# A change to a kernel

A Trainium2 kernel in raw Bass. Each change is traced through the code before it is run; then its result is given, and at the end why.

## The inputs

From the reference program:

~~~python
D_MODEL = 1024
BATCH = 1
SEQ = 256
DEPTH = 2
N_DIFF_HEADS = 8
DIFF_HEAD_DIM = D_MODEL // N_DIFF_HEADS // 2
ROPE_THETA = 10000.0
Q_BLOCK = 128
D_RNN = D_MODEL
N_LRU_BLOCKS = 8
LRU_BLOCK = D_RNN // N_LRU_BLOCKS
CONV_WIDTH = 4
LRU_C = 8.0
D_FF = 2816
N_EXPERTS = 8
TOP_K = 2
D_FF_EXPERT = 3584
EXPERT_BLOCK = 256
D_PLE = 256
NORM_EPS = 1e-6
SUBLN_EPS = 1e-5
kernel_name = 'hybrid_diffattn_rglru_moe'
~~~

The reference program's inputs, by name, type and shape:

~~~text
x: float32 [1, 256, 1024]
p: float32 [2, 1, 256, 256]
ln_mix: float32 [2, 1024]
ln_ffn: float32 [2, 1024]
ln_ple: float32 [2, 1024]
ln_final: float32 [1024]
ple_w_proj: float32 [2, 256, 1024]
ple_w_gate: float32 [2, 1024, 1024]
attn_wq: float32 [1, 1024, 1024]
attn_wk: float32 [1, 1024, 1024]
attn_wv: float32 [1, 1024, 1024]
attn_wo: float32 [1, 1024, 1024]
attn_lambda_q1: float32 [1, 64]
attn_lambda_k1: float32 [1, 64]
attn_lambda_q2: float32 [1, 64]
attn_lambda_k2: float32 [1, 64]
attn_subln: float32 [1, 128]
ffn_w_gate: float32 [1, 1024, 2816]
ffn_w_up: float32 [1, 1024, 2816]
ffn_w_down: float32 [1, 2816, 1024]
lru_w_in_x: float32 [1, 1024, 1024]
lru_w_in_y: float32 [1, 1024, 1024]
lru_conv_w: float32 [1, 4, 1024]
lru_conv_b: float32 [1, 1024]
lru_gate_a_w: float32 [1, 8, 128, 128]
lru_gate_a_b: float32 [1, 1024]
lru_gate_x_w: float32 [1, 8, 128, 128]
lru_gate_x_b: float32 [1, 1024]
lru_lambda: float32 [1, 1024]
lru_w_out: float32 [1, 1024, 1024]
moe_w_router: float32 [1, 1024, 8]
moe_w_gate: float32 [1, 8, 1024, 3584]
moe_w_up: float32 [1, 8, 1024, 3584]
moe_w_down: float32 [1, 8, 3584, 1024]
~~~

## The kernel

This version passes the check below. Parts that the changes do not touch are left out, as marked.

~~~python
import math
from contextlib import ExitStack
import numpy as np
import concourse.bass as bass
from concourse import mybir
F32 = mybir.dt.float32
F32R = mybir.dt.float32r
I32 = mybir.dt.int32
ALU = mybir.AluOpType
ACT = mybir.ActivationFunctionType
AX = mybir.AxisListType
P = 128
SEQ = 256
TB = SEQ // P
D = 1024
KD = D // P
BANK = 512
H = 8
HD = D // H // 2
FF = 2816
E = 8
FE = 3584
DP = 256
KP = DP // P
CONV = 4
EPS = 1e-6
SUB_EPS = 1e-5
LAMBDA_INIT = 0.8 - 0.6 * math.exp(-0.3 * 0)
NEG = -1e30
SLOTS = 7
SLOT = 4096
UNIT = 2048
HI_RING = 3
LO_RING = 2
CHUNK = 512
EXTRA = 3
ITEMS = E + EXTRA
def plan():
    order = [(n, 2) for n in ("k0", "k1", "q0", "q1", "v0")] + [None, None, ("v1", 2), ("o0", 2), ("o1", 2)]
    steps = -(-FF // CHUNK)
    for j in range(steps):
        n = 2 if (j + 1) * CHUNK <= FF else 1
        order += [(f"g{j}", n), (f"u{j}", n)]
        if j:
            order.append((f"d{j - 1}", 2))
    order.append((f"d{steps - 1}", n))
    order += [("pp", 1), ("pg0", 2), ("pg1", 2), None]
    order += [("x0", 2), ("x1", 2), None, ("ga0", 1), ("y0", 2), ("ga1", 1), ("y1", 2), ("ro0", 2), ("ro1", 2), None]
    return order
def moe_plan():
    steps = FE // CHUNK
    names = []
    for j in range(steps):
        names += [f"g{j}", f"u{j}"] + ([f"d{j - 1}"] if j else [])
    return names + [f"d{steps - 1}"]
def build(nc, x, p, ln_mix, ln_ffn, ln_ple, ln_final, ple_w_proj, ple_w_gate,
# ... lines 57 to 84 left out
    SHIFT = position % SLOTS
    assert SHIFT == 0
    MOE = moe_plan()
    G_ITEM, U_ITEM = len(MOE), 2 * len(MOE)
# ... lines 89 to 92 left out
    LAND_ITEM = 16 * (G_ITEM // SLOTS)
    moe_unit_abs = {n: [U0 + u for u in us] for n, us in moe_unit.items()}
    POST = ["pp", "pg0", "pg1"]
# ... lines 96 to 98 left out
    def columns(w, n0, n):
        return w[:, n0:n0 + n].rearrange("(k p) n -> p k n", p=P)
    def rows(w, r0, n):
        return w[r0:r0 + n, :].rearrange("(k p) n -> p k n", p=P)
# ... lines 103 to 111 left out
    FSTEPS = -(-FF // CHUNK)
# ... lines 113 to 117 left out
    with ExitStack() as ctx:
        def sb(name, shape, dt=F32):
            return ctx.enter_context(nc.sbuf_tensor(name, shape, dt))
        def sem(name):
            return ctx.enter_context(nc.semaphore(name))
# ... lines 123 to 127 left out
        xh = sb("xh", [P, KD, SEQ], F32R)
        xl = sb("xl", [P, KD, SEQ], F32R)
# ... lines 130 to 136 left out
        N_ROWS = 3 * 2 * KD + (CONV + 4) * KD + 1
# ... lines 138 to 160 left out
        ps = ctx.enter_context(nc.psum_tensor("ps", [P, 8, BANK], F32))
        def col(which, k):
            return prm[:, which * KD + k:which * KD + k + 1]
        MIX, FFN, PLE, CW, CB, BA, BX, LAM = 0, 2, 4, 6, 10, 11, 12, 13
        SUB = prm[:, N_ROWS - 1:N_ROWS]
# ... lines 166 to 184 left out
        XPW = SEQ + CONV - 1
# ... lines 186 to 190 left out
        lru_h = raw[:, SLOTS - 1, 0:2048].rearrange("p (k t) -> p k t", k=KD)
# ... lines 192 to 194 left out
        lru_y = [u_half[0], four(xn[:, 1, :])]
# ... lines 196 to 228 left out
        sig_ready, tanh_ready, sqrt_ready, scan_read, scan_ready, gelu_ready, z_ready, zh_ready, zl_ready = map(sem, (
            "sig_ready", "tanh_ready", "sqrt_ready", "scan_read", "scan_ready", "gelu_ready", "z_ready", "zh_ready", "zl_ready"))
# ... lines 231 to 238 left out
        def _(sp):
# ... lines 240 to 291 left out
            for i, name in enumerate(POST):
# ... lines 293 to 296 left out
                else:
                    src = columns(ple_w_gate[1], int(name[2]) * CHUNK, CHUNK)
                dst = raw[:, s, 0:src.shape[1] * src.shape[2]].rearrange("p (k n) -> p k n", k=src.shape[1])
                sp.dma_start(dst, src).then_inc(landed[s], 16)
# ... lines 301 to 306 left out
        def _(pool):
            pool.memset(ident[:], 0.0).then_inc(zeroed, 1)
            pool.memset(mask[:], 0.0).then_inc(zeroed, 1)
            pool.memset(tri[:], 1.0).then_inc(zeroed, 1)
            pool.memset(ones[:], 1.0).then_inc(consts, 1)
            pool.wait_ge(zeroed, 3)
            pool.affine_select(out=ident[:], in_=ident[:], compare_op=ALU.not_equal, fill=1.0, base=0,
                               pattern=[[-1, P]], channel_multiplier=1).then_inc(consts, 1)
            pool.affine_select(out=mask[:], in_=mask[:], compare_op=ALU.is_ge, fill=NEG, base=0,
                               pattern=[[-1, P]], channel_multiplier=1).then_inc(consts, 1)
            pool.affine_select(out=tri[:], in_=tri[:], compare_op=ALU.is_ge, fill=0.0, base=-1,
                               pattern=[[1, P]], channel_multiplier=-1).then_inc(consts, 1)
            pool.iota(iota_row[:], [[1, P]], base=0, channel_multiplier=0,
                      allow_small_or_imprecise_dtypes=True).then_inc(consts, 1)
            pool.iota(rev[:], [[0, TB], [-1, E]], base=E, channel_multiplier=0,
                      allow_small_or_imprecise_dtypes=True).then_inc(consts, 1)
            for i, w in enumerate((attn_lambda_q1, attn_lambda_q2, attn_lambda_k1, attn_lambda_k2)):
                pool.dma_start(lam_in[:, i, :], w).then_inc(lam_landed, 16)
            pool.dma_start(rw[:], moe_w_router[0].rearrange("(k p) e -> p k e", p=P)).then_inc(rw_in, 16)
            for n in range(4):
                if n:
                    pool.wait_ge(rot_psum, n)
                for t in range(TB):
                    pool.wait_ge(rot_parts, TB * n + t + 1)
                    pool.tensor_tensor(rot[:, t, :], rot_a[:, t, :], rot_b[:, t, :], ALU.add).then_inc(rot_ready, 1)
            pool.wait_ge(res_added, 12)
            pool.memset(xp[:, :, 0:CONV - 1], 0.0).then_inc(xp_zero, 1)
            for c in range(2):
                pool.wait_ge(sig_ready, c + 1)
                pool.wait_ge(conv_ready, c + 1)
                pool.tensor_tensor(lru_iu[c], lru_i[c], u_half[c], ALU.mult).then_inc(scan_read, 1)
                pool.wait_ge(scan_ready, c + 1)
                pool.wait_ge(gelu_ready, c + 1)
                z = lru_h[:, 4 * c:4 * c + 4, :]
                pool.tensor_tensor(z, z, lru_y[c], ALU.mult).then_inc(z_ready, 1)
        @block.tensor
        def _(pe):
            def bank(b, c0=0, n=BANK):
                return ps[:, b, c0:c0 + n]
            def hi(u, off, n):
                return w_hi[:, (u % HI_RING), off:off + n]
            def lo(u, off, n):
                return w_lo[:, (u % LO_RING), off:off + n]
            def project(us, base, kind, width, a_hi, a_lo, tbs, banks, k_total, first=True, last=True, fresh=None,
                        halfway=None):
                per = k_total // len(us)
                for i, u in enumerate(us):
                    pieces = []
                    for kk in range(per):
                        k = i * per + kk
                        if kind == "columns":
                            pieces.append((k, 0, kk * width, width))
                        else:
                            pieces += [(k, n, kk * D + n * BANK, BANK) for n in range(2)]
                    pe.wait_ge(hi_done, base + (u + 1))
                    for t in range(tbs):
                        for k, n, off, w in pieces:
                            if fresh is not None and t == 0 and k % 2 == 0:
                                pe.wait_ge(fresh[0], fresh[2] + k // 2 + 1)
                                pe.wait_ge(fresh[1], fresh[2] + k // 2 + 1)
                            b = bank(banks[t][n], 0, w)
                            pe.matmul(b, a_hi[:, k, t * P:(t + 1) * P], hi(u, off, w), start=(first and k == 0), stop=False,
                                      skip_group_check=True)
                            pe.matmul(b, a_lo[:, k, t * P:(t + 1) * P], hi(u, off, w), start=False, stop=False,
                                      skip_group_check=True)
                    pe.wait_ge(lo_done, base + (u + 1))
                    for t in range(tbs):
                        for k, n, off, w in pieces:
                            mm = pe.matmul(bank(banks[t][n], 0, w), a_hi[:, k, t * P:(t + 1) * P], lo(u, off, w),
                                           start=False, stop=(last and k == k_total - 1), skip_group_check=True)
                    mm.then_inc(unit_used, 1)
                    if halfway and i == 0:
                        halfway()
            def turn(src, ready, b0, done, halves=(0, 1)):
                for half in halves:
                    ready(half)
                    for k in range(4 * half, 4 * half + 4):
                        for t in range(TB):
                            tr = pe.transpose(bank(b0 + k // 2, (k % 2) * SEQ + t * P, P), src[:, t, k * P:(k + 1) * P], ident[:])
                        if k % 2:
                            tr.then_inc(done, 1)
            def added(count):
                return lambda half: pe.wait_ge(res_added, count + TB * (half + 1))
            def normed(n):
                return xh_ready, xl_ready, 4 * n
            def gated_ffn(steps, us_of, base, a_hi, a_lo, th, tl, hid_at, tbs, pairs, acc, done, width, fresh=None):
                for j in range(steps):
                    w = width[j]
# ... lines 395 to 398 left out
                    project(us_of[f"g{j}"], base, "columns", w, a_hi, a_lo, tbs, g_banks, KD,
                            fresh=None if j else fresh)
                    if j or not isinstance(done, int) or done:
                        pe.wait_ge(hTh_ready, tbs * j + done)
                        pe.wait_ge(hTl_ready, tbs * j + done)
                    project(us_of[f"u{j}"], base, "columns", w, a_hi, a_lo, tbs, u_banks, KD)
                    if j:
                        down(j - 1, us_of, base, th, tl, tbs, acc, steps, width)
                    for t in range(tbs):
                        pe.wait_ge(hid_ready, tbs * j + (t + 1) + done)
                        for c in range(w // P):
                            tr = pe.transpose(bank(g_banks[t][0], c * P, P), hid_at(t)[:, c * P:(c + 1) * P], ident[:])
                        tr.then_inc(hT_psum, 1)
            def down(j, us_of, base, th, tl, tbs, acc, steps, width):
                project(us_of[f"d{j}"], base, "rows", D, th, tl, tbs, acc, width[j] // P,
                        first=(j == 0), last=(j == steps - 1))
            def transposed_project(name, banks, fresh=None):
                for i, u in enumerate(unit_of[name]):
                    pe.wait_ge(hi_done, u + 1)
                    for c in range(4):
                        for kk in range(4):
                            k = 4 * i + kk
                            if fresh is not None and c == 0 and k % 2 == 0:
                                pe.wait_ge(fresh[0], fresh[2] + k // 2 + 1)
                                pe.wait_ge(fresh[1], fresh[2] + k // 2 + 1)
                            w = hi(u, kk * CHUNK + c * P, P)
                            pe.matmul(bank(banks[c], 0, SEQ), w, xh[:, k, :], start=(k == 0), stop=False,
                                      skip_group_check=True)
                            pe.matmul(bank(banks[c], 0, SEQ), w, xl[:, k, :], start=False, stop=False,
                                      skip_group_check=True)
                    pe.wait_ge(lo_done, u + 1)
                    for c in range(4):
                        for kk in range(4):
                            k = 4 * i + kk
                            mm = pe.matmul(bank(banks[c], 0, SEQ), lo(u, kk * CHUNK + c * P, P), xh[:, k, :],
                                           start=False, stop=(k == KD - 1), skip_group_check=True)
                    mm.then_inc(unit_used, 1)
            def turn_embedding(layer, b):
                pe.wait_ge(p_landed, 16 * (layer + 1))
                for k in range(KP):
                    for t in range(TB):
                        tr = pe.transpose(bank(b, k * SEQ + t * P, P), p_in[layer][:, t, k * P:(k + 1) * P], ident[:])
                tr.then_inc(pT_psum, 1)
            def embedding(layer, us_of, base, norm, ready):
                pe.wait_ge(pTh_ready, layer + 1)
                pe.wait_ge(pTl_ready, layer + 1)
                project(us_of["pp"], base, "rows", D, pTh[layer], pTl[layer], TB, [[0, 1], [2, 3]], KP)
                turn(res, ready, 4, xT_psum)
                for c in range(2):
                    project(us_of[f"pg{c}"], base, "columns", BANK, xh, xl, TB, [[4 + 2 * c], [5 + 2 * c]], KD,
                            fresh=None if c else normed(norm))
            pe.wait_ge(consts, 6)
            pe.wait_ge(x_in, 16)
            pe.wait_ge(x_in1, 16)
            turn(res, lambda half: None, 0, xT_psum)
            pe.wait_ge(rows_landed, 16 * 9)
            pe.transpose(bank(7, 0, N_ROWS), rows_in[0:N_ROWS, :], ident[0:N_ROWS, 0:N_ROWS]).then_inc(prm_psum, 1)
            def rot_transposes(n, banks):
                pe.wait_ge(rot_ready, TB * (n + 1))
                for t in range(TB):
                    for c in range(4):
                        tr = pe.transpose(bank(banks[c // 2], (c % 2) * SEQ + t * P, P), rot[:, t, c * P:(c + 1) * P], ident[:])
                tr.then_inc(rot_psum, 1)
            def attn_project(us, banks, fresh=None, halfway=None):
                project(us, 0, "columns", BANK, xh, xl, TB, [[banks[0]], [banks[1]]], KD, fresh=fresh, halfway=halfway)
            attn_project(unit_of["k0"], (4, 5), fresh=normed(0))
            pe.wait_ge(prm_ready, 1)
            attn_project(unit_of["k1"], (6, 7))
# ... lines 467 to 474 left out
            def scores(n):
# ... lines 476 to 481 left out
                for m in range(2):
                    for i in range(nh):
                        mm = pe.matmul(bank(2 * (n % 2) + m, i * keys, keys),
                                       qT[m * HD:(m + 1) * HD, h0 + i, qb * P:(qb + 1) * P],
                                       kT[m * HD:(m + 1) * HD, h0 + i, 0:keys], start=True, stop=True)
                mm.then_inc(scored, 1)
            def weights_times_values(n):
                qb, h0, nh = tiles[n]
# ... lines 490 to 492 left out
                for i in range(nh):
                    for kb in range(qb + 1):
                        c = i * (qb + 1) + kb
                        tr = pe.transpose(bank(4 + n % 2, c * P, P), sc_sb[n % 2][:, 0, c * P:(c + 1) * P], ident[:])
                tr.then_inc(wT_psum, 1)
                pe.wait_ge(wT_ready, n + 1)
                if n == 2:
                    pe.wait_ge(o_copied, 1)
                for i in range(nh):
                    h = h0 + i
                    for kb in range(qb + 1):
                        c = i * (qb + 1) + kb
                        mm = pe.matmul(bank(6 + h // 4, (h % 4) * P, P), wT[n % 2][:, c * P:(c + 1) * P],
                                       v_sb[:, kb, h * P:(h + 1) * P], start=(kb == 0), stop=(kb == qb))
                mm.then_inc(pv_done, 1)
            scores(0)
            scores(1)
            pe.wait_ge(qk_ready, 2)
            pe.wait_ge(lam_ready, 1)
            pe.matmul(bank(6, 0, 1), ones[0:1, :], lam_t[0:1, 4:5], start=True, stop=True).then_inc(lam_psum, 1)
            pe.wait_ge(nlam_ready, 1)
            attn_project(unit_of["v1"], (6, 7))
# ... lines 515 to 518 left out
            pe.wait_ge(masked, len(tiles))
            pe.wait_ge(o_ready, TB)
            turn(xn, lambda half: None, 0, oT_psum)
            attn_project(unit_of["o0"], (4, 5), fresh=(oh_ready, ol_ready, 0))
            attn_project(unit_of["o1"], (6, 7), halfway=lambda: turn(res, added(0), 0, xT_psum, (0,)))
            turn(res, added(0), 0, xT_psum, (1,))
            dense_acc = [[4, 6], [5, 7]]
            gated_ffn(FSTEPS, unit_of, 0, xh, xl, hTh, hTl, lambda t: hid[:, t, :], TB,
                      ((0, 1), (2, 3)), dense_acc, 0, fwidth, fresh=normed(1))
            turn_embedding(0, 0)
            pe.wait_ge(hTh_ready, TB * FSTEPS)
            pe.wait_ge(hTl_ready, TB * FSTEPS)
            down(FSTEPS - 1, unit_of, 0, hTh, hTl, TB, dense_acc, FSTEPS, fwidth)
            embedding(0, unit_of, 0, 2, added(4))
            turn(xn, lambda half: pe.wait_ge(xn_ready, TB * (half + 1)), 4, xT_psum)
            transposed_project("x0", (0, 1, 2, 3), fresh=normed(3))
            transposed_project("x1", (4, 5, 6, 7))
            def lru_gates(c):
                u = unit_of[f"ga{c}"][0]
                pe.wait_ge(uh_ready, c + 1)
                pe.wait_ge(hi_done, u + 1)
                pe.wait_ge(ul_ready, c + 1)
                pe.wait_ge(lo_done, u + 1)
                if c:
                    pe.wait_ge(sig_ready, 1)
                for b in range(4):
                    for g in range(2):
                        o = bank(b, g * SEQ, SEQ)
                        w = g * BANK + b * P
                        pe.matmul(o, hi(u, w, P), uh[:, b, :], start=True, stop=False)
                        pe.matmul(o, hi(u, w, P), ul[:, b, :], start=False, stop=False)
                        mm = pe.matmul(o, lo(u, w, P), uh[:, b, :], start=False, stop=True)
                mm.then_inc(unit_used, 1)
            lru_gates(0)
            pe.wait_ge(xp_ready, 2)
            transposed_project("y0", (4, 5, 6, 7))
            lru_gates(1)
            pe.wait_ge(gelu_ready, 1)
            transposed_project("y1", (4, 5, 6, 7))
            pe.wait_ge(sig_ready, 2)
            for c in range(2):
                project(unit_of[f"ro{c}"], 0, "rows", D, xh[:, 4 * c:4 * c + 4, :], xl[:, 4 * c:4 * c + 4, :], TB,
                        [[0, 2], [1, 3]], 4, first=(c == 0), last=(c == 1), fresh=(zh_ready, zl_ready, 2 * c))
            turn(res, added(12), 4, xT_psum)
            pe.wait_ge(xh_ready, 20)
            pe.wait_ge(xl_ready, 20)
            pe.wait_ge(rw_h_ready, 1)
            pe.wait_ge(rw_l_ready, 1)
            for t in range(TB):
                for k in range(KD):
                    for i, (a, w) in enumerate(((xh, rw_h), (xl, rw_h), (xh, rw_l))):
                        mm = pe.matmul(bank(4 + t, 0, E), a[:, k, t * P:(t + 1) * P], w[:, k, :],
                                       start=(k == 0 and i == 0), stop=(k == KD - 1 and i == 2))
            mm.then_inc(logits_ready, 1)
            turn_embedding(1, 0)
            chose = route[:, 4]
            pe.wait_ge(chosen, 1)
            pe.matmul(bank(6, 0, E), tri[:], chose[:, 0, :], start=True, stop=True)
            pe.matmul(bank(7, 0, E), ones[:], chose[:, 0, :], start=True, stop=False)
            pe.matmul(bank(7, 0, E), tri[:], chose[:, 1, :], start=False, stop=True)
            pe.matmul(bank(5, 0, E), ones[:], chose[:, 0, :], start=True, stop=False)
            pe.matmul(bank(5, 0, E), ones[:], chose[:, 1, :], start=False, stop=True).then_inc(ranked, 1)
            def gather(n):
                pe.wait_ge(sel_ready, n + 1)
                for k in range(KD):
                    for t in range(TB):
                        mm = pe.matmul(bank(6 + k // 4, (k % 4) * P, P), xn[:, t, k * P:(k + 1) * P], sel[:, t, :],
                                       start=(t == 0), stop=(t == TB - 1))
                mm.then_inc(gathered, 1)
            gather(0)
            pe.wait_ge(items_ready, 1)
            extra = pe.value_load(ctl[0:1, EXTRA:EXTRA + 1], min_val=0, max_val=EXTRA)
            items = pe.snap(extra + E)
            STEPS = FE // CHUNK
            moe_acc = [[4, 5]]
            dense_hid = TB * FSTEPS
            with pe.Fori(0, items) as it:
# ... lines 596 to 613 left out
                for t in range(TB):
                    for n in range(2):
                        mm = pe.matmul(bank(scatter_banks[2 * t + n]), sel_gT[:, t * P:(t + 1) * P],
                                       y_sb[:, n * BANK:(n + 1) * BANK], start=True, stop=True)
                mm.then_inc(scattered, 1)
            n_added = 4 * items + 12
            pe.wait_ge(res_added, n_added + 2)
            embedding(1, post_unit, U_ITEM * items, 5, added(n_added))
        @block.scalar
        def _(act):
            class split:
                at = 0
            def split_dense(upto):
                while split.at < min(upto, U0):
                    u = split.at
                    split.at += 1
                    name, off, n = unit_shape[u]
                    s = slot_of[name]
                    act.wait_ge(landed[s], landed_of[name])
                    if u >= HI_RING:
                        act.wait_ge(unit_used, u - HI_RING + 1)
                    act.activation(w_hi[:, u % HI_RING, 0:n], raw[:, s, off:off + n], ACT.Copy).then_inc(hi_done, 1)
            def split_moe(it, first, upto):
                for u in range(first, min(upto, U_ITEM)):
                    g = u // 2
                    s = moe_slot[g]
                    turn = sum(x == s for x in moe_slot[:g + 1])
                    act.wait_ge(landed[s], LAND_ITEM * it + (LAND0[s] + 16 * turn))
                    act.wait_ge(unit_used, U_ITEM * it + (U0 + u - HI_RING + 1))
                    off = (u % 2) * UNIT
                    act.activation(w_hi[:, (U0 + u) % HI_RING, :], raw[:, s, off:off + UNIT], ACT.Copy).then_inc(hi_done, 1)
            def squares(junk=lambda t: xn[:, t, :]):
                for t in range(TB):
                    act.activation(junk(t), res[:, t, :], ACT.Square, accum_out=ss[:, t:t + 1]).then_inc(squared, 1)
            def half_squares(c, count):
                for t in range(TB):
                    act.wait_ge(res_added, count + (TB * c + t + 1))
                    h = slice(c * BANK, (c + 1) * BANK)
                    act.activation(xn[:, t, h], res[:, t, h], ACT.Square,
                                   accum_out=ss_half[:, c, t:t + 1]).then_inc(squared, 1)
            def root(n):
                act.wait_ge(mean_ready, n + 1)
                act.activation(ss[:, 4:6], ss[:, 2:4], ACT.Sqrt).then_inc(root_ready, 1)
            def norm_hi(n, gain, b0):
                for k in range(KD):
                    if k % 2 == 0:
                        act.wait_ge(xT_psum, 4 * n + k // 2 + 1)
                    a = act.activation(xh[:, k, :], ps[:, b0 + k // 2, (k % 2) * SEQ:(k % 2 + 1) * SEQ], ACT.Copy,
                                       scale=col(gain, k))
                    if k % 2:
                        a.then_inc(xh_ready, 1)
# ... lines 665 to 688 left out
            split_dense(used("k1") + 2)
            def copy_turned(n, banks, dst, c):
                act.wait_ge(rot_psum, n + 1)
                for b in range(2):
                    a = act.activation(dst[:, 4 * c + 2 * b:4 * c + 2 * b + 2, :],
                                       ps[:, banks[b], :].rearrange("p (k t) -> p k t", k=2), ACT.Copy)
                a.then_inc(qk_ready, 1)
# ... lines 696 to 703 left out
            def copy_values(c, name):
                act.wait_ge(unit_used, used(name))
                act.wait_ge(rstd_ready, 1)
                for t in range(TB):
                    a = act.activation(v_sb[:, t, c * BANK:(c + 1) * BANK], ps[:, 4 + 2 * c + t, :], ACT.Copy,
                                       scale=ss[:, 6 + t:7 + t])
                a.then_inc(v_ready, 1)
            copy_values(0, "v0")
            def exps(n):
                qb, h0, nh = tiles[n]
                keys = (qb + 1) * P
                act.wait_ge(max_ready, n + 1)
                for m in range(2):
                    for i in range(nh):
                        s = sc_sb[n % 2][:, m, i * keys:(i + 1) * keys]
                        a = act.activation(s, s, ACT.Exp, scale=HD ** -0.5, bias=mx[:, n % 2, m, i:i + 1],
                                           accum_out=den[:, n % 2, m, i:i + 1])
                a.then_inc(exp_ready, 1)
            def o_root_of(qb):
                act.wait_ge(o_mean, qb + 1)
                act.activation(ss_o[:, 1, qb, :], ss_o[:, 0, qb, :], ACT.Sqrt).then_inc(o_root, 1)
# ... lines 725 to 775 left out
            def embedding_in(layer):
                act.wait_ge(pT_psum, layer + 1)
                act.activation(pTh[layer], ps[:, 0, :].rearrange("p (k t) -> p k t", k=KP), ACT.Copy).then_inc(pTh_ready, 1)
# ... lines 779 to 781 left out
            def embedding_gate(c, used_to, added):
                act.wait_ge(unit_used, used_to)
                if c:
                    act.wait_ge(res_added, added + TB)
                for t in range(TB):
                    act.activation(sig[:, t, :], ps[:, 4 + 2 * c + t, :], ACT.Sigmoid,
                                   scale=ss[:, 6 + t:7 + t]).then_inc(gate_ready, 1)
# ... lines 789 to 803 left out
            def conv_in(c, name):
                act.wait_ge(unit_used, used(name))
                if c == 0:
                    act.wait_ge(xp_zero, 1)
                else:
                    act.wait_ge(conv_ready, 1)
                b0 = 4 * c
                for b in range(4):
                    k = 4 * c + b
                    act.activation(u_half[c][:, b, :], ps[:, b0 + b, 0:SEQ], ACT.Identity, scale=col(CW + CONV - 1, k),
                                   bias=col(CB, k))
                act.activation(xp[:, :, CONV - 1:], ps[:, b0:b0 + 4, 0:SEQ], ACT.Copy).then_inc(xp_ready, 1)
            def conv_out(c):
                act.wait_ge(conv_ready, c + 1)
                if c:
                    act.wait_ge(unit_used, used("ga0"))
                act.activation(uh, u_half[c], ACT.Copy).then_inc(uh_ready, 1)
            def gates(c):
                act.wait_ge(unit_used, used(f"ga{c}"))
                for b in range(4):
                    k = 4 * c + b
                    act.activation(lru_r[c][:, b, :], ps[:, b, 0:SEQ], ACT.Sigmoid, bias=col(BA, k))
                    a = act.activation(lru_i[c][:, b, :], ps[:, b, SEQ:2 * SEQ], ACT.Sigmoid, bias=col(BX, k))
                a.then_inc(sig_ready, 1)
            def decays(c):
                act.wait_ge(sig_ready, c + 1)
                if c:
                    act.wait_ge(scan_read, 2)
                for b in range(4):
                    act.activation(lru_h[:, 4 * c + b, :], lru_r[c][:, b, :], ACT.Exp, scale=lru_c[:, 3, 4 * c + b:4 * c + b + 1])
                for b in range(4):
                    a = act.activation(lru_r[c][:, b, :], lru_r[c][:, b, :], ACT.Tanh, scale=lru_c[:, 5, 4 * c + b:4 * c + b + 1])
                a.then_inc(tanh_ready, 1)
                act.wait_ge(tanh_ready, c + 1)
                if c:
                    act.wait_ge(scan_in, 1)
                act.activation(sq_half, lru_r[c], ACT.Sqrt).then_inc(sqrt_ready, 1)
            def gelu(c):
                act.wait_ge(unit_used, used(f"y{c}"))
                if c:
                    act.wait_ge(scan_ready, 1)
                else:
                    act.wait_ge(scan_read, 1)
                act.activation(lru_y[c], ps[:, 4:8, 0:SEQ], ACT.Gelu_apprx_tanh).then_inc(gelu_ready, 1)
            def z_hi(c):
                act.wait_ge(z_ready, c + 1)
                act.wait_ge(unit_used, used("y1") - 1 + c)
                for k in (4 * c, 4 * c + 2):
                    act.activation(xh[:, k:k + 2, :], lru_h[:, k:k + 2, :], ACT.Copy).then_inc(zh_ready, 1)
            split_dense(used("x0") + 2)
            conv_in(0, "x0")
            split_dense(used("x1") + 2)
            conv_out(0)
            conv_in(1, "x1")
            split_dense(used("ga0") + 2)
            act.wait_ge(lru_ready, 1)
            gates(0)
            conv_out(1)
            split_dense(used("y0") + 2)
            gelu(0)
            decays(0)
            split_dense(used("ga1") + 2)
            gates(1)
            decays(1)
            split_dense(used("y1") + 1)
            z_hi(0)
            split_dense(used("y1") + 2)
            gelu(1)
            z_hi(1)
            act.dma_start(p_in[1], p[1, 0].rearrange("(t p) d -> p t d", p=P)).then_inc(p_landed, 16)
            split_dense(used("ro1") + 2)
            act.wait_ge(rw_in, 16)
            act.activation(rw_h[:], rw[:], ACT.Copy).then_inc(rw_h_ready, 1)
            norm_hi(4, FFN + 1, 4)
            act.wait_ge(res_added, 16)
            squares()
            root(4)
            embedding_in(1)
            act.wait_ge(gap_ready, 1)
            act.activation(small[:, 6, :], small[:, 5, :], ACT.Exp).then_inc(gap_exp, 1)
            def gathered_hi(n):
                act.wait_ge(gathered, n + 1)
                for k in range(KD):
                    a = act.activation(xh[:, k, 0:P], ps[:, 6 + k // 4, (k % 4) * P:(k % 4 + 1) * P], ACT.Copy,
                                       scale=col(FFN + 1, k))
                a.then_inc(gh_ready, 1)
# ... lines 890 to 893 left out
            STEPS = FE // CHUNK
            with act.Fori(0, items) as it:
# ... lines 896 to 899 left out
                act.wait_ge(selT_psum, it + 1)
                act.activation(sel_gT, ps[:, 2, 0:SEQ], ACT.Copy).then_inc(selT_ready, 1)
                for j in range(STEPS):
                    u = moe_unit[f"g{j}"][-1] + 1
# ... lines 904 to 920 left out
            def split_post(first, upto):
                for i in range(first, upto):
                    u = U0 + i
                    g = next(x for x, name in enumerate(POST) if u in post_unit[name])
                    s = (SHIFT + g) % SLOTS
                    off = (u - post_unit[POST[g]][0]) * UNIT
                    act.wait_ge(landed[s], LAND_ITEM * items + (LAND0[s] + 16))
                    act.wait_ge(unit_used, base + (u - HI_RING + 1))
                    act.activation(w_hi[:, u % HI_RING, :], raw[:, s, off:off + UNIT], ACT.Copy).then_inc(hi_done, 1)
# ... lines 930 to 943 left out
        def _(dve):
            chain = [0]
            def link(ins):
                chain[0] += 1
                ins.then_inc(dve_chain, 1)
                dve.wait_ge(dve_chain, chain[0])
            class split:
                at = 0
            def split_dense(upto):
                while split.at < min(upto, U0):
                    u = split.at
                    split.at += 1
                    name, off, n = unit_shape[u]
                    dve.wait_ge(hi_done, u + 1)
                    if u >= LO_RING:
                        dve.wait_ge(unit_used, u - LO_RING + 1)
                    dve.tensor_tensor(w_lo[:, u % LO_RING, 0:n], raw[:, slot_of[name], off:off + n],
                                      w_hi[:, u % HI_RING, 0:n].bitcast(F32), ALU.subtract).then_inc(lo_done, 1)
            def split_moe(it, first, upto):
                for u in range(first, min(upto, U_ITEM)):
                    s = moe_slot[u // 2]
                    off = (u % 2) * UNIT
                    dve.wait_ge(hi_done, U_ITEM * it + (U0 + u + 1))
                    dve.wait_ge(unit_used, U_ITEM * it + (U0 + u - LO_RING + 1))
                    dve.tensor_tensor(w_lo[:, (U0 + u) % LO_RING, :], raw[:, s, off:off + UNIT],
                                      w_hi[:, (U0 + u) % HI_RING, :].bitcast(F32), ALU.subtract).then_inc(lo_done, 1)
            def rest(out, psum, gain, rounded):
                return dve.scalar_tensor_tensor(out=out, in0=psum, scalar=gain, in1=rounded.bitcast(F32),
                                                op0=ALU.mult, op1=ALU.subtract)
            after_squares = (2, 4, 6, 10, 12, 14, 18)
            def mean(n):
                dve.wait_ge(squared, after_squares[n])
                if n in (3, 6):
                    link(dve.tensor_tensor(ss[:, 0:2], ss_half[:, 0, :], ss_half[:, 1, :], ALU.add))
                dve.tensor_scalar(ss[:, 2:4], ss[:, 0:2], 1.0 / D, EPS, ALU.mult, ALU.add).then_inc(mean_ready, 1)
            def rstd(n):
                dve.wait_ge(root_ready, n + 1)
                dve.reciprocal(ss[:, 6:8], ss[:, 4:6]).then_inc(rstd_ready, 1)
                dve.wait_ge(rstd_ready, n + 1)
            def scale_tokens():
                for t in range(TB):
                    dve.tensor_scalar(xn[:, t, :], res[:, t, :], ss[:, 6 + t:7 + t], None, ALU.mult).then_inc(xn_ready, 1)
            def norm_lo(n, gain, b0):
                for k in range(KD):
                    if k % 2 == 0:
                        dve.wait_ge(xh_ready, 4 * n + k // 2 + 1)
                    a = rest(xl[:, k, :], ps[:, b0 + k // 2, (k % 2) * SEQ:(k % 2 + 1) * SEQ], col(gain, k), xh[:, k, :])
                    if k % 2:
                        a.then_inc(xl_ready, 1)
            def add_residual(b, t, n):
                dve.tensor_tensor(res[:, t, n * BANK:(n + 1) * BANK], res[:, t, n * BANK:(n + 1) * BANK],
                                  ps[:, b, :], ALU.add).then_inc(res_added, 1)
# ... lines 996 to 1017 left out
            def lru_constants():
# ... lines 1019 to 1032 left out
                dve.tensor_scalar(s2, lru_c[:, 5, :], -2.0, None, ALU.mult).then_inc(lru_ready, 1)
            def rotate(n, name, banks):
                dve.wait_ge(unit_used, used(name))
                for t in range(TB):
# ... lines 1037 to 1090 left out
            def o_copy(n, qb):
                dve.wait_ge(pv_done, n)
                for b in range(2):
                    a = dve.tensor_copy(xn[:, qb, b * BANK:(b + 1) * BANK], ps[:, 6 + b, :])
                a.then_inc(o_copied, 1)
            def o_mean_of(qb):
                dve.wait_ge(o_squared, qb + 1)
                dve.tensor_scalar(ss_o[:, 0, qb, :], ss_o[:, 2, qb, :], 1.0 / P, SUB_EPS, ALU.mult, ALU.add).then_inc(o_mean, 1)
            def o_normalise(qb):
                dve.wait_ge(o_root, qb + 1)
                link(dve.reciprocal(ss_o[:, 2, qb, :], ss_o[:, 1, qb, :]))
                dve.wait_ge(o_copied, qb + 1)
                o3 = xn[:, qb, :].rearrange("p (h e) -> p h e", h=H)
                dve.tensor_tensor(o3, o3, ss_o[:, 2, qb, :].unsqueeze(2).broadcast_to([P, H, P]), ALU.mult).then_inc(o_ready, 1)
# ... lines 1105 to 1126 left out
            for k in range(4):
                dve.wait_ge(oh_ready, k + 1)
                rest(xl[:, 2 * k:2 * k + 2, :], ps[:, k, :].rearrange("p (k t) -> p k t", k=2), gsub[:, 0:1],
                     xh[:, 2 * k:2 * k + 2, :]).then_inc(ol_ready, 1)
            for c in range(2):
                split_dense(used(f"o{c}") + 1)
# ... lines 1133 to 1155 left out
            def embedding_rest(layer):
                dve.wait_ge(pTh_ready, layer + 1)
                dve.tensor_tensor(pTl[layer], ps[:, 0, :].rearrange("p (k t) -> p k t", k=KP), pTh[layer].bitcast(F32),
                                  ALU.subtract).then_inc(pTl_ready, 1)
# ... lines 1160 to 1165 left out
            def embedding_sum(layer, between):
                for c in range(2):
                    for t in range(TB):
                        dve.wait_ge(gate_ready, TB * (2 * layer + c) + t + 1)
                        link(dve.tensor_tensor(sig[:, t, :], sig[:, t, :], ps[:, 2 * t + c, :], ALU.mult))
                        r = res[:, t, c * BANK:(c + 1) * BANK]
                        dve.tensor_tensor(r, r, sig[:, t, :], ALU.add).then_inc(res_added, 1)
                    if c == 0:
                        between()
# ... lines 1175 to 1188 left out
            def conv(c):
                dve.wait_ge(xp_ready, c + 1)
                for i in range(CONV - 1):
                    for b in range(4):
                        a = dve.scalar_tensor_tensor(out=u_half[c][:, b, :], in0=xp[:, b, i:i + SEQ],
                                                     scalar=col(CW + i, 4 * c + b), in1=u_half[c][:, b, :],
                                                     op0=ALU.mult, op1=ALU.add)
                    if i < CONV - 2:
                        link(a)
                a.then_inc(conv_ready, 1)
            def conv_lo(c):
                dve.wait_ge(uh_ready, c + 1)
                dve.tensor_tensor(ul, u_half[c], uh.bitcast(F32), ALU.subtract).then_inc(ul_ready, 1)
            def scan(c):
                g = lru_h[:, 4 * c:4 * c + 4, :]
                r, i_u = lru_r[c], lru_iu[c]
                dve.wait_ge(scan_read, c + 1)
                dve.wait_ge(sqrt_ready, c + 1)
                link(dve.tensor_scalar(g, g, 1.0, None, ALU.add))
                link(dve.scalar_tensor_tensor(out=r, in0=r, scalar=1.0, in1=g, op0=ALU.add, op1=ALU.mult))
                link(dve.scalar_tensor_tensor(out=r, in0=r, scalar=-4.0, in1=g, op0=ALU.add, op1=ALU.mult))
                link(dve.scalar_tensor_tensor(out=sq_half, in0=r, scalar=-0.5, in1=sq_half, op0=ALU.mult, op1=ALU.mult))
                dve.tensor_scalar(r, r, -0.5, -1.0, ALU.mult, ALU.add)
                dve.tensor_tensor(i_u, sq_half, i_u, ALU.mult).then_inc(scan_in, 1)
                dve.wait_ge(scan_in, c + 1)
                for b in range(4):
                    a = dve.tensor_tensor_scan(lru_h[:, 4 * c + b, :], r[:, b, :], i_u[:, b, :], 0.0, ALU.mult, ALU.add)
                a.then_inc(scan_ready, 1)
            def z_lo(c):
                for k in (4 * c, 4 * c + 2):
                    dve.wait_ge(zh_ready, k // 2 + 1)
                    dve.tensor_tensor(xl[:, k:k + 2, :], lru_h[:, k:k + 2, :], xh[:, k:k + 2, :].bitcast(F32),
                                      ALU.subtract).then_inc(zl_ready, 1)
            split_dense(used("x0") + 2)
            conv(0)
            split_dense(used("x1") + 1)
            conv_lo(0)
            split_dense(used("ga0") + 1)
            conv(1)
            split_dense(used("ga0") + 2)
            conv_lo(1)
            split_dense(used("y0") + 2)
            scan(0)
            split_dense(used("ga1") + 2)
            z_lo(0)
            split_dense(used("y1") + 1)
            scan(1)
            split_dense(used("y1") + 2)
            z_lo(1)
            split_dense(used("ro1") + 1)
            dve.wait_ge(unit_used, used("ro1"))
            for n in range(2):
                for t in range(TB):
                    add_residual(2 * n + t, t, n)
            dve.wait_ge(rw_h_ready, 1)
            dve.tensor_tensor(rw_l[:], rw[:], rw_h[:].bitcast(F32), ALU.subtract).then_inc(rw_l_ready, 1)
            norm_lo(4, FFN + 1, 4)
            dve.wait_ge(res_added, 16)
            mean(4)
            rstd(4)
            embedding_rest(1)
            scale_tokens()
            logit, eq, one, second, chose, gate, left, rank = (route[:, i] for i in range(8))
            top1, top2, m = small[:, 0, :], small[:, 1, :], small[:, 2, :]
            wide = lambda a: a.unsqueeze(2).broadcast_to([P, TB, E])
            def first_of_max(values, best, onehot):
                link(dve.tensor_reduce(best, values, AX.X, ALU.max))
                link(dve.tensor_tensor(eq, values, wide(best), ALU.is_equal))
                link(dve.tensor_tensor(eq, eq, rev[:], ALU.mult))
                link(dve.tensor_reduce(m, eq, AX.X, ALU.max))
                link(dve.tensor_tensor(onehot, eq, wide(m), ALU.is_equal))
# ... lines 1260 to 1301 left out
            def one_hots(n):
                one = bass.ds(n, 1)
                dve.tensor_copy(cur[:, 0:TB].unsqueeze(2), item_pos[:, :, one])
                dve.tensor_copy(cur[:, TB:2 * TB].unsqueeze(2), item_gate[:, :, one]).then_inc(cur_ready, 1)
                dve.wait_ge(cur_ready, n + 1)
                for t in range(TB):
                    dve.tensor_scalar(sel[:, t, :], iota_row[:], cur[:, t:t + 1], None, ALU.is_equal)
                    a = dve.tensor_scalar(sel_g[:, t, :], iota_row[:], cur[:, t:t + 1], cur[:, TB + t:TB + t + 1],
                                          ALU.is_equal, ALU.mult)
                a.then_inc(sel_ready, 1)
            def gathered_lo(n):
                dve.wait_ge(gh_ready, n + 1)
                for k in range(KD):
                    a = rest(xl[:, k, 0:P], ps[:, 6 + k // 4, (k % 4) * P:(k % 4 + 1) * P], col(FFN + 1, k),
                             xh[:, k, 0:P])
                a.then_inc(gl_ready, 1)
# ... lines 1318 to 1322 left out
            STEPS = FE // CHUNK
# ... lines 1324 to 1354 left out
            def split_post(first, upto):
                for i in range(first, upto):
                    u = U0 + i
                    g = next(x for x, name in enumerate(POST) if u in post_unit[name])
                    s = (SHIFT + g) % SLOTS
                    off = (u - post_unit[POST[g]][0]) * UNIT
                    dve.wait_ge(hi_done, base + (u + 1))
                    dve.wait_ge(unit_used, base + (u - LO_RING + 1))
                    dve.tensor_tensor(w_lo[:, u % LO_RING, :], raw[:, s, off:off + UNIT],
                                      w_hi[:, u % HI_RING, :].bitcast(F32), ALU.subtract).then_inc(lo_done, 1)
# ... lines 1365 to 1379 left out
def rope_table():
    f32 = np.float32
    inv = f32(1.0) / np.power(f32(10000.0), np.arange(0, HD, 2, dtype=f32) / f32(HD)).astype(f32)
    angle = np.arange(SEQ, dtype=f32)[:, None] * inv[None, :]
    return np.ascontiguousarray(np.stack([np.cos(angle), np.sin(angle), -np.sin(angle)], axis=1).astype(f32))
NAMES = ["x", "p", "ln_mix", "ln_ffn", "ln_ple", "ln_final", "ple_w_proj", "ple_w_gate", "attn_wq", "attn_wk",
# ... lines 1386 to 1389 left out
def kernel(**inputs):
# ... lines 1391 to 1397 left out
    for name, a in arrays.items():
        args[name[3:]] = nc.dram_tensor(name, a.shape, mybir.dt.from_np(a.dtype), kind="ExternalInput").ap()
    args["out"] = nc.dram_tensor("out_0", (1, SEQ, D), F32, kind="ExternalOutput").ap()
# ... lines 1401 to 1404 left out
~~~

## The check

Each version is built for the chip and then run in the instruction-level simulator with its race detector on. The run must end, and the outputs must be finite and agree with the reference within bounds. A version can fail by a data race, a semaphore race, a deadlock, NaN or inf, wrong values, a read of memory that it has not written, or a refusal by the build. The simulator fills memory that was never written with NaN and refuses most reads of bytes that still belong to an earlier tile. The race detector takes semaphore waits and drains, with what follows from them, as order. Queue order serves between TensorE's matmuls and transposes, except in the row-tile case below; on another engine it does not order a compute instruction's write after an earlier compute instruction's read, whatever the distance. It also counts as data races, when nothing orders them, two engines on one PSUM bank and 32-partition quadrant, reads included; two matmuls from different row tiles of one tiling mode into one bank and quadrant; and two Pool instructions in which different Q7 cores both read or both write the same 16 partitions, the cores being counted from each operand's start partition. A wait on an engine's compute instruction covers its earlier compute instructions. Most reads of SBUF or PSUM bytes last written under another tensor's name are refused, padding included.

## Change 1, to the kernel above

~~~diff
--- before.py
+++ after.py
@@ -335,10 +335,6 @@
                 pool.wait_ge(sig_ready, c + 1)
                 pool.wait_ge(conv_ready, c + 1)
                 pool.tensor_tensor(lru_iu[c], lru_i[c], u_half[c], ALU.mult).then_inc(scan_read, 1)
-                pool.wait_ge(scan_ready, c + 1)
-                pool.wait_ge(gelu_ready, c + 1)
-                z = lru_h[:, 4 * c:4 * c + 4, :]
-                pool.tensor_tensor(z, z, lru_y[c], ALU.mult).then_inc(z_ready, 1)
         @block.tensor
         def _(pe):
             def bank(b, c0=0, n=BANK):
@@ -412,7 +408,7 @@
             def down(j, us_of, base, th, tl, tbs, acc, steps, width):
                 project(us_of[f"d{j}"], base, "rows", D, th, tl, tbs, acc, width[j] // P,
                         first=(j == 0), last=(j == steps - 1))
-            def transposed_project(name, banks, fresh=None):
+            def transposed_project(name, banks, fresh=None, c0=0):
                 for i, u in enumerate(unit_of[name]):
                     pe.wait_ge(hi_done, u + 1)
                     for c in range(4):
@@ -422,15 +418,15 @@
                                 pe.wait_ge(fresh[0], fresh[2] + k // 2 + 1)
                                 pe.wait_ge(fresh[1], fresh[2] + k // 2 + 1)
                             w = hi(u, kk * CHUNK + c * P, P)
-                            pe.matmul(bank(banks[c], 0, SEQ), w, xh[:, k, :], start=(k == 0), stop=False,
+                            pe.matmul(bank(banks[c], c0, SEQ), w, xh[:, k, :], start=(k == 0), stop=False,
                                       skip_group_check=True)
-                            pe.matmul(bank(banks[c], 0, SEQ), w, xl[:, k, :], start=False, stop=False,
+                            pe.matmul(bank(banks[c], c0, SEQ), w, xl[:, k, :], start=False, stop=False,
                                       skip_group_check=True)
                     pe.wait_ge(lo_done, u + 1)
                     for c in range(4):
                         for kk in range(4):
                             k = 4 * i + kk
-                            mm = pe.matmul(bank(banks[c], 0, SEQ), lo(u, kk * CHUNK + c * P, P), xh[:, k, :],
+                            mm = pe.matmul(bank(banks[c], c0, SEQ), lo(u, kk * CHUNK + c * P, P), xh[:, k, :],
                                            start=False, stop=(k == KD - 1), skip_group_check=True)
                     mm.then_inc(unit_used, 1)
             def turn_embedding(layer, b):
@@ -553,8 +549,7 @@
             pe.wait_ge(xp_ready, 2)
             transposed_project("y0", (4, 5, 6, 7))
             lru_gates(1)
-            pe.wait_ge(gelu_ready, 1)
-            transposed_project("y1", (4, 5, 6, 7))
+            transposed_project("y1", (4, 5, 6, 7), c0=SEQ)
             pe.wait_ge(sig_ready, 2)
             for c in range(2):
                 project(unit_of[f"ro{c}"], 0, "rows", D, xh[:, 4 * c:4 * c + 4, :], xl[:, 4 * c:4 * c + 4, :], TB,
@@ -844,7 +839,7 @@
                     act.wait_ge(scan_ready, 1)
                 else:
                     act.wait_ge(scan_read, 1)
-                act.activation(lru_y[c], ps[:, 4:8, 0:SEQ], ACT.Gelu_apprx_tanh).then_inc(gelu_ready, 1)
+                act.activation(lru_y[c], ps[:, 4:8, c * SEQ:(c + 1) * SEQ], ACT.Gelu_apprx_tanh).then_inc(gelu_ready, 1)
             def z_hi(c):
                 act.wait_ge(z_ready, c + 1)
                 act.wait_ge(unit_used, used("y1") - 1 + c)
@@ -860,13 +855,13 @@
             gates(0)
             conv_out(1)
             split_dense(used("y0") + 2)
-            gelu(0)
             decays(0)
             split_dense(used("ga1") + 2)
+            gelu(0)
+            split_dense(used("y1") + 1)
             gates(1)
+            z_hi(0)
             decays(1)
-            split_dense(used("y1") + 1)
-            z_hi(0)
             split_dense(used("y1") + 2)
             gelu(1)
             z_hi(1)
@@ -1214,6 +1209,11 @@
                 for b in range(4):
                     a = dve.tensor_tensor_scan(lru_h[:, 4 * c + b, :], r[:, b, :], i_u[:, b, :], 0.0, ALU.mult, ALU.add)
                 a.then_inc(scan_ready, 1)
+            def z_of(c):
+                dve.wait_ge(scan_ready, c + 1)
+                dve.wait_ge(gelu_ready, c + 1)
+                z = lru_h[:, 4 * c:4 * c + 4, :]
+                dve.tensor_tensor(z, z, lru_y[c], ALU.mult).then_inc(z_ready, 1)
             def z_lo(c):
                 for k in (4 * c, 4 * c + 2):
                     dve.wait_ge(zh_ready, k // 2 + 1)
@@ -1229,11 +1229,12 @@
             conv_lo(1)
             split_dense(used("y0") + 2)
             scan(0)
+            z_of(0)
             split_dense(used("ga1") + 2)
             z_lo(0)
-            split_dense(used("y1") + 1)
+            split_dense(used("y1") + 2)
             scan(1)
-            split_dense(used("y1") + 2)
+            z_of(1)
             z_lo(1)
             split_dense(used("ro1") + 1)
             dve.wait_ge(unit_used, used("ro1"))
~~~

### Trace

1. The diff, hunk by hunk.
 - Pool loop: loses the waits on `scan_ready` and `gelu_ready`, and the multiply of `lru_h` by `lru_y[c]` with its `z_ready` increment.
 - `transposed_project`: gains `c0=0`, the start column in the PSUM bank (three matmul outputs).
 - PE body: `pe.wait_ge(gelu_ready, 1)` goes; `y1` now writes banks 4–7 at `c0=SEQ`, columns 256–511.
 - `gelu`: reads `ps[:, 4:8, c * SEQ:(c + 1) * SEQ]`.
 - ACT order: `gelu(0)` moves behind `decays(0)` and `split_dense(used("ga1") + 2)`; `split_dense(used("y1") + 1)` moves before `gates(1)`; `z_hi(0)` moves before `decays(1)`.
 - DVE: new `z_of`.
 - DVE order: `z_of(0)` after `scan(0)`, `z_of(1)` after `scan(1)`; the split up to `used("y1") + 2` comes before `scan(1)`.

2. Unit numbering. The definition of `used` is left out, but its uses fix it: `copy_values` waits `unit_used >= used(name)` before reading that product, and `z_hi` takes `used("y1") - 1` as the first `y1` unit done. So `used(name)` is the last unit's index plus one. Let a = `used("y0")`. By `plan()`, after `y0` come `ga1` (one unit, a), `y1` (a+1, a+2), `ro0` (a+3, a+4). Hence `used("ga1")` = a+1 and `used("y1")` = a+3.

3. The Pool removal and `z_of`. Does the product keep its operands ordered? `z_of(c)` waits `scan_ready >= c + 1`, which covers DVE's own scan writes to `lru_h`, and `gelu_ready >= c + 1`, which covers ACT's write of `lru_y[c]`. It is a DVE `tensor_tensor` over SBUF, and each slice starts at partition 0. `z_hi(c)` waits `z_ready >= c + 1`, and `z_lo(c)` follows through `zh_ready`. All `z_ready` increments come from DVE, one per c. Pool keeps its `scan_read` increments. This part closes.

4. `c0` in `transposed_project`. Columns 256 to 511 are 256 fp32 values, which end at the bank's 512. The calls for x0, x1 and y0 keep c0 = 0. `y1`'s `start=(k == 0)` clears written-bits over the whole bank, but y0 is a finished group by then: PE runs both matmul streams in program order, and the clear changes bits, not data. The y0 values survive in columns 0–255, so the values themselves are not spoiled.

5. The same banks are now in use by two engines. `gelu(0)` on ACT reads banks 4–7, columns 0–255, while `y1` on PE writes banks 4–7, columns 256–511, all 128 partitions. The Trainium skill's PSUM page says two engines on one bank and quadrant collide even at disjoint columns. So the question is whether anything orders `gelu(0)` before the first `y1` matmul, now that `pe.wait_ge(gelu_ready, 1)` is gone.

6. PE's waits up to the first `y1` matmul.
 - `lru_gates(1)`: `uh_ready >= 2`, `hi_done >= a+1`, `ul_ready >= 2`, `lo_done >= a+1`, `sig_ready >= 1`.
 - `y1`, i = 0: `pe.wait_ge(hi_done, u + 1)` with u = a+1, hence `hi_done >= a+2`. No `fresh` is passed, so the hi matmuls start at once.

7. Who gives those increments, in ACT order: `gates(0)` gives `sig_ready` 1; `conv_out(1)` gives `uh_ready` 2; `split_dense(used("y0") + 2)` rounds units up to a+1, so `hi_done` reaches a+2 there. Then `decays(0)`, then `split_dense(used("ga1") + 2)` (unit a+2, `hi_done` a+3), and only then `gelu(0)`. Unit a+1 needs `unit_used >= a-1`, unit a+2 needs a, that is, y0 finished. So both hi halves of `y1` are published before `gelu(0)` is issued.
 On DVE, `conv_lo(1)` gives `ul_ready` 2 and `split_dense(used("y0") + 2)` gives `lo_done` for units a and a+1, both before `scan(0)` and `z_of(0)`. Their ring waits are `unit_used >= a-1` and a, which PE meets with y0.

8. Could the lo side order it instead? DVE's lo of unit a+2 comes after `z_of(0)`, which waits `gelu_ready >= 1`, so the lo pass of `y1`'s second unit does follow `gelu(0)`. That is too late: unit a+1's hi pass (32 matmuls), its lo pass (16) and unit a+2's hi pass (32) precede it on PE and need only `hi_done >= a+3` and `lo_done >= a+2`. None of those implies `gelu_ready`.

9. The other direction: does `gelu(0)` follow the `y1` writes? It waits `unit_used >= a` and, through `scan_read >= 1`, Pool's first product. `unit_used` a is y0's last unit; `y1` counts a+2 and a+3. Nothing before it in ACT waits on `y1`: `decays(0)` waits `sig_ready`, `tanh_ready`. So the read and those writes have no order either way.
 ACT has twelve activations and a square root of `decays(0)` plus a weight split before `gelu(0)`, while PE has only 24 gate matmuls before `y1`, so an actual overlap is plausible as well as unordered.

10. Deadlock. ACT's split of unit a+3 waits `unit_used >= a+1` (`ga1`), met. `z_hi(0)` waits `z_ready >= 1` and `unit_used >= a+2`; `y1`'s first unit needs `lo_done >= a+2`, published before `scan(0)`. `decays(1)` waits `scan_read >= 2` (from `gates(1)`) and `scan_in >= 1`. DVE's split of unit a+4 waits `hi_done >= a+5`, which ACT gives after `decays(1)`, and `unit_used >= a+3`, which follows lo of a+2. No cycle appears.

11. Other buffers. `gelu(0)` overwrites `u_half[0]` after `scan_read >= 1`, Pool's last read of it. `z_hi(0)` overwrites `xh[:, 0:4]` after `y1`'s first unit, the only `y1` unit reading k = 0..3. `gelu(1)` waits `unit_used >= a+3`, all of `y1`, and the next PE use of banks 4–7, `turn(res, added(12), 4, ...)`, waits on residual sums that follow `z_of(1)`. These close.

12. Weighing: the values would be right, no wait can hang, and no unwritten read shows. What stands is the unordered pair of ACT's `gelu(0)` read and PE's first `y1` writes in banks 4–7, same quadrants, present on every schedule. The forecast is a data race by PSUM bank conflict.

Verdict before the run: it fails with a data race (chance of passing: 4 in 100).

### Result

The version failed with a data race.

~~~text
PsumBankConflict: PSUM bank conflict (core 0): Activation READ(ps) and the earlier PE WRITE(ps) both use PSUM bank 4, partitions 0-31, and nothing orders them: the earlier instruction is PE instruction #1930 and engine Activation is only synchronized with PE instructions through #1898.
Prior Instruction I-2735 :  PE Matmult out=[dt.float32@ps_set+2304:[[4096, 128], [1, 256]]] in=[dt.float32r@xl_set+768:[[2048, 128], [1, 256]], dt.float32r@w_hi_set+5632:[[6144, 128], [1, 128]]] start_tensor_calc=False stop_tensor_calc=False tile_size=(128, 128) tile_position=(0, 0) 
Current Instruction I-4520 : ACT Activation wait:S[scan_read]>=1 out=[dt.float32@region_set+1152:[[2560, 128], [1, 1024]]] in=[dt.float32@ps_set+2048:[[4096, 128], [512, 4], [1, 256]], 0, 1, 0] func=ActivationFunctionType.Gelu_apprx_tanh  update:S[gelu_ready]++1
~~~

## Trying a fix

Steps 5 to 9 found this: the message's Activation is `gelu(0)`, reading bank 4 at columns 0–255; PE #1930 is `y1`'s eighth matmul, at 256–511; #1898 is `y0`'s last, 24 gate matmuls earlier. The removed wait on `gelu_ready` must precede `y1`.

~~~diff
--- before.py
+++ after.py
@@ -550,4 +550,5 @@
             transposed_project("y0", (4, 5, 6, 7))
             lru_gates(1)
+            pe.wait_ge(gelu_ready, 1)
             transposed_project("y1", (4, 5, 6, 7), c0=SEQ)
             pe.wait_ge(sig_ready, 2)
~~~

The wait orders the read of banks 4–7 before every `y1` write. `gelu(0)` needs only `y0` finished and Pool's first product, so no cycle forms, even with `z_hi(0)` ahead of `decays(1)`. The remaining risk is a hidden race: Pool's second product no longer follows `scan_ready` 1, and the placement of `lru_iu[1]` is not printed. The original gap between scans may have protected a shared buffer. A pass is likelier. Chance of passing: 81 in 100.

The patched version passed the check.

The run bears out the missing order, and the patched version passed the check; it was not run on a chip. The patch cures the fault, giving up `y1` beside `gelu(0)`, so `c0=SEQ` gains no such overlap. Moving `gelu(0)` back before `decays(0)`, with the wait kept, would keep the same order; it was not run. "24 gate matmuls earlier" is short: #1930 comes 32 matmuls after #1898, that is, 24 gate matmuls and then eight of `y1`'s, of which it is the eighth. The forecast's shared buffer was a guess at left-out lines.

## Why change 1 failed

The rule that decides is on the Trainium skill's PSUM page: two engines may not touch one PSUM bank and quadrant at once, even at disjoint columns. Before the change, `pe.wait_ge(gelu_ready, 1)` protected these banks. On a chip, an overlap raises an error and a colliding reader mostly gets wrong data. That overlap on a chip is not run.

The trace in hindsight. The forecast before the first run was right. Steps 5 to 8 decided it: the same banks, the lost wait, and `hi_done` published before `gelu(0)`. Step 9 is false in one count: "ACT has twelve activations and a square root of `decays(0)`"; the code gives four Exp and four Tanh, eight, plus one Sqrt. The finding does not rest on it. The meaning of `used` in step 2 was inferred from its uses, its definition being left out. The patched version ran to the end with the moved lines of ACT, DVE and Pool in place, which agrees with steps 10 and 11 for that version.

To carry over. When a change moves a matmul's output to free columns of a bank that another engine still reads, and drops the wait on that reader, check order by PSUM bank and quadrant, not by column.
